# A change to a kernel

A Trainium2 kernel in raw Bass. Each change is traced through the code before it is run; then its result is given, and at the end why.

## The inputs

From the reference program:

~~~python
D_MODEL = 1024
BATCH = 1
SEQ = 1024
DEPTH = 1
DEC_BATCH = 8
DEC_SEQ = 8
PAST_LEN = 2048
PAGE_SIZE = 128
N_HEADS = 8
HEAD_DIM = 64
ATT_WIDTH = N_HEADS * HEAD_DIM
IDX_HEADS = 8
IDX_DIM = 64
TOPK_MAX = 256
Q_BLOCK = 128
HG_HEADS = 4
HG_DK = 128
HG_DV = 128
HG_QK_WIDTH = HG_HEADS * HG_DK
HG_WIDTH = HG_HEADS * HG_DV
HG_CHUNK = 64
PLE_DIM = 256
RMS_EPS = 1e-6
IN_SPLITS = (ATT_WIDTH, ATT_WIDTH, ATT_WIDTH, ATT_WIDTH, IDX_HEADS * IDX_DIM, IDX_DIM, IDX_HEADS, HG_QK_WIDTH, HG_QK_WIDTH, HG_WIDTH, HG_WIDTH, D_MODEL, D_MODEL)
N_IN = sum(IN_SPLITS)
kernel_name = "hybrid_dsa_hgrn2_gated_merge_step"
_drawn_inputs = setup_inputs
def setup_inputs(seed: int = 0) -> dict:
    key = jax.random.key(seed)
    ks = jax.random.split(key, 24)
    n_pages = PAST_LEN // PAGE_SIZE
    n_used = DEC_BATCH * n_pages
    n_phys = n_used + n_used // 4
    def nrm(k, shape, scale):
        return jax.random.normal(k, shape, jnp.float32) * scale
    perm = jax.random.permutation(ks[0], n_phys)
    page_table = perm[:n_used].reshape(DEC_BATCH, n_pages).astype(jnp.int32)
    lb_noise = nrm(ks[1], (DEPTH + 1, HG_QK_WIDTH), 0.3)
    hgrn_lb_logits = lb_noise.at[DEPTH].add(1.0)
    return {
        "x_prompt": nrm(ks[2], (BATCH, SEQ, D_MODEL), 1.0),
        "x_sample": nrm(ks[3], (DEC_BATCH, DEC_SEQ, D_MODEL), 1.0),
        "p_prompt": nrm(ks[4], (DEPTH, BATCH, SEQ, PLE_DIM), 1.0),
        "p_sample": nrm(ks[5], (DEPTH, DEC_BATCH, DEC_SEQ, PLE_DIM), 1.0),
        "cache_k": nrm(ks[6], (DEPTH, n_phys, PAGE_SIZE, N_HEADS, HEAD_DIM), 1.0),
        "cache_v": nrm(ks[7], (DEPTH, n_phys, PAGE_SIZE, N_HEADS, HEAD_DIM), 1.0),
        "cache_kidx": nrm(ks[8], (DEPTH, n_phys, PAGE_SIZE, IDX_DIM), 1.0),
        "state_hgrn": nrm(ks[9], (DEPTH, DEC_BATCH, HG_HEADS, HG_DK, HG_DV), 0.5),
        "page_table": page_table,
        "g_pre": 1.0 + nrm(ks[10], (DEPTH, D_MODEL), 0.05),
        "g_post": 1.0 + nrm(ks[11], (DEPTH, D_MODEL), 0.05),
        "w_in": nrm(ks[12], (DEPTH, D_MODEL, N_IN), D_MODEL ** -0.5),
        "hgrn_lb_logits": hgrn_lb_logits,
        "hgrn_norm_g": 1.0 + nrm(ks[13], (DEPTH, HG_DV), 0.05),
        "w_branch_a": nrm(ks[14], (DEPTH, ATT_WIDTH, D_MODEL), ATT_WIDTH ** -0.5),
        "w_branch_b": nrm(ks[15], (DEPTH, HG_WIDTH, D_MODEL), HG_WIDTH ** -0.5),
        "w_out": nrm(ks[16], (DEPTH, D_MODEL, D_MODEL), D_MODEL ** -0.5),
        "w_ple_gate": nrm(ks[17], (DEPTH, D_MODEL, D_MODEL), D_MODEL ** -0.5),
        "w_ple_proj": nrm(ks[18], (DEPTH, PLE_DIM, D_MODEL), PLE_DIM ** -0.5),
    }
def setup_inputs(seed=0):
    import zlib
    import numpy as np
    out = dict(_drawn_inputs(seed))
    spreads = {}
    factors = {}
    for name, (base, spread) in spreads.items():
        noise = np.random.default_rng([zlib.crc32(name.encode()), seed]).standard_normal(out[name].shape)
        drawn = base * np.exp(spread * noise) if base else spread * noise
        out[name] = jnp.asarray(drawn.astype(out[name].dtype))
    for name, factor in factors.items():
        out[name] = (out[name] * factor).astype(out[name].dtype)
    return out
~~~

## The kernel

This version passes the check below. Parts that the changes do not touch are left out, as marked.

~~~python
import concourse.bass as bass
from concourse import mybir
from contextlib import ExitStack
fp32 = mybir.dt.float32
bf16 = mybir.dt.bfloat16
f32r = mybir.dt.float32r
i32 = mybir.dt.int32
u8 = mybir.dt.uint8
ALU = mybir.AluOpType
ACT = mybir.ActivationFunctionType
AX = mybir.AxisListType
P = 128
D = 1024
KD = D // P
SEQ, BS, TS = 1024, 8, 8
NS = BS * TS
NT = SEQ + NS
QT = SEQ // P
TILES = QT + 1
H, HD = 8, 64
AW = H * HD
HP = AW // P
TOPK = 256
FIRST_SEL = TOPK // P
HH = 4
# ... lines 26 to 32 left out
WC = 256
NW = 2
TC = 384
LEVELS = 7
O_Q, O_K, O_V, O_GA, O_QI, O_KI = 0, 512, 1024, 1536, 2048, 2560
O_WI, O_HQ, O_HF, O_HV, O_HG, O_MA, O_MB = 2624, 2632, 3144, 3656, 4168, 4680, 5704
KIW = O_HQ - O_KI
def rows_of(i):
    return P if i < QT else NS
def hybrid_layer(nc, x_p, x_s, p_p, p_s, ck, cv, cki, st, pt, g_pre, g_post, w_in, lbl, hg_g, w_a, w_b, w_o,
                 w_pg, w_pp, y_p, y_s, k_p, v_p, ki_p, s_p, k_s, v_s, ki_s, s_s):
    with ExitStack() as ctx:
# ... lines 45 to 59 left out
        ident = take(128)
        identb = take(64).bitcast(bf16)
# ... lines 62 to 73 left out
        lb = take(HH)
        omlb = take(HH)
# ... lines 76 to 78 left out
        stat = take(5)
# ... lines 80 to 85 left out
        HN = top[0]
        hnT = take(KD * NT).rearrange("p (k t) -> p k t", k=KD)
        hn_lo = rounded("hn_lo", HN, KD, NT)
        Y = top[0]
        hn_hi = rounded("hn_hi", Y, KD, NT)
# ... lines 91 to 95 left out
        W0 = top[0]
        wbuf = [take(KD * WC).rearrange("p (k n) -> p k n", k=KD) for _ in range(NW)]
        Z = top[0]
        moff = [P * i * (i + 1) // 2 for i in range(QT + 1)]
        def at(start):
            place = [start]
            def here(words):
                a = place[0]
                place[0] += words
                return place_at(a, words)
            return here
# ... lines 107 to 124 left out
        NGB = 3
        xm = at(Z)
        gb = [xm(NT) for _ in range(NGB)]
        zt = [xm(NT) for _ in range(2)]
        ZM = Z + 5 * NT
        mb_p = xm(moff[QT] // 2).bitcast(bf16)
# ... lines 131 to 147 left out
        qT = at(Z)(HP * NT).rearrange("p (k t) -> p k t", k=HP)
        attT = qT
        assert HP * NT <= 5 * NT
        xq = at(ZS)
        KT = xq(HP * NT).rearrange("p (k t) -> p k t", k=HP)
        VN = xq(TILES * AW).rearrange("p (i n) -> p i n", i=TILES)
        KN = VN
        xe = at(YW)
        NPP = 3
# ... lines 157 to 170 left out
        outm = xf(P)
        smx, (snm, srs, sri) = xf(8), [xf(1) for _ in range(3)]
# ... lines 173 to 199 stand in the diff
        xn = at(ZS + HP * NT + TILES * AW)
        gl = [xn(NT), xn(NT), at(Z + HP * NT)(NT)]
        mixT = at(ZS)(KD * NT).rearrange("p (k t) -> p k t", k=KD)
        xo = at(Y + HH * NT)
# ... lines 204 to 219 left out
        slots = []
        def t_slots(name, mat, kc, c0, n, b0=0):
            for c in range(c0, c0 + n, WC):
                units.append((mat, kc, c, WC))
                for half in range(2):
                    slots.append((name, "T", len(units) - 1, half, b0 + (c - c0) // P + half))
        def n_slots(name, mat, c0, n):
            for c in range(c0, c0 + n, WC):
                units.append((mat, KD, c, min(WC, c0 + n - c)))
                for half in range(2):
                    slots.append((name, "N", len(units) - 1, half, c - c0))
        seg = {}
        mark = 0
        def segment(name):
            nonlocal mark
            seg[name] = (mark, len(slots))
            mark = len(slots)
        units.append((w_in, KD, O_KI, KIW))
        slots.append(("ki", "T", 0, 0, 0))
        t_slots("qi", w_in, KD, O_QI, AW)
# ... lines 240 to 245 stand in the diff
        t_slots("q", w_in, KD, O_Q, AW)
        n_slots("k", w_in, O_K, AW)
        segment("qk")
# ... lines 249 to 268 stand in the diff
            return PS[:, 512 * b:512 * (b + 3)]
        T_CHUNKS = [(0, TC), (TC, TC), (2 * TC, NT - 2 * TC)]
        def t_parts(n, dst):
            ps = slot_ps(n)
            two = ps[:, 0:1024].rearrange("p (j t) -> p j t", j=2)[:, :, 0:TC]
            return [(two, dst[:, 0:2 * TC].rearrange("p (j t) -> p j t", j=2)),
                    (ps[:, 1024:1024 + NT - 2 * TC], dst[:, 2 * TC:NT])]
        def qi_pieces(n):
            ps, blk = slot_ps(n), slots[n][4]
# ... lines 278 to 283 left out
        def bank(b, n=1):
            return PS[:, 512 * b:512 * (b + n)]
# ... lines 286 to 289 left out
        NA = len(att_steps)
# ... lines 291 to 308 left out
        def side(view, g, l, right):
            t0, t1 = tokens(g)
            half = 1 << l
            v = view[:, :, t0:t1].rearrange("p h (n b) -> p h n b", b=2 * half)
            return v[:, :, :, half:] if right else v[:, :, :, 0:half]
        def decay(g, l, right):
            t0, t1 = tokens(g)
            half = 1 << l
# ... lines 317 to 334 left out
        def sem(name):
            if name not in made:
                made[name] = ctx.enter_context(nc.semaphore(name))
            return made[name]
        free_sem = {(e, par): sem(f"slot_free_{e}{par}") for e in ("act", "dve") for par in range(2)}
        def freed(n):
            e = "act" if slots[n][0] in FREED_BY_ACT else "dve"
            k = sum((s_[0] in FREED_BY_ACT) == (e == "act") for s_ in slots[n % 2:n + 1:2])
            return free_sem[e, n % 2], k
        def filled(n):
            u = slots[n][2]
            if unit_end[u] == n:
                return sem("unit_used"), u + 1
            return sem("slot_full"), sum(unit_end[s__[2]] != m_ for m_, s__ in enumerate(slots[:n + 1]))
# ... lines 349 to 352 left out
            def run(ins, s_):
                count[s_.name] = count.get(s_.name, 0) + 1
                ins.then_inc(s_, 1)
                eng.wait_ge(s_, count[s_.name])
# ... lines 357 to 359 left out
        def smp_keep(eng, run, copy, e):
            kind, b, x = e
# ... lines 362 to 378 left out
                eng.wait_ge(sem("smp_out"), b + 1)
# ... lines 380 to 397 left out
        def _(sp):
# ... lines 399 to 401 left out
                sp.dma_start(o, i).then_inc(sem("stored"), 16)
# ... lines 403 to 413 left out
            def units_to(n):
                nonlocal nu
                for u in range(nu, min(n, len(units))):
                    mat, kc, c, w = units[u]
                    if u >= NW:
                        sp.wait_ge(*raw_free(u - NW))
                    sp.dma_start(wbuf[u % NW][:, 0:kc, 0:w],
                                 mat[0].rearrange("(k p) n -> p k n", p=P)[:, :, c:c + w])\
                      .then_inc(sem(f"unit_load{u % NW}"), 16)
                nu = max(nu, n)
            for i in range(1, TILES):
# ... lines 425 to 428 left out
                sp.dma_start(xt[i % 3][0:rows_of(i), :], x_rows(i)).then_inc(sem(f"x_load{i % 3}"), 16)
            units_to(3)
            sp.wait_ge(sem("small_load"), 16 * 5)
            for b in range(0, BS, 2):
                idx_load(sp, b)
                if b == 0:
                    units_to(seg_unit["gates"] + 1)
                    sp.wait_ge(sem("ring_free"), 2)
                    store(ki_p[0, 0].rearrange("(i p) d -> p i d", p=P), kiN[:, 0:QT, 0:64])
# ... lines 438 to 465 stand in the diff
                    if n >= NKP:
# ... lines 467 to 473 stand in the diff
            def gates_to(m):
                nonlocal ngl
                for g in range(ngl, min(m, len(back))):
                    if g >= NGL:
                        u = g - NGL + 1
# ... lines 479 to 489 stand in the diff
                if b + 2 < BS:
                    sp.dma_start(S0[b % 2], st[0, b + 2].rearrange("h k v -> k h v"))\
                      .then_inc(sem(f"state_load{b % 2}"), 16)
            sp.wait_ge(sem("hg_state"), QT)
            store(s_p[0, 0].rearrange("h k v -> k h v"), S[QT % 2])
            gates_to(2 * HP)
            sp.wait_ge(sem("gated"), HH)
            sp.wait_ge(sem("stored"), 16 * stores)
# ... lines 498 to 505 left out
            sp.wait_ge(sem("unit_used"), len(units))
# ... lines 507 to 513 left out
            for i in range(TILES):
                sp.wait_ge(sem("out_y"), i + 1)
                r = rows_of(i)
                dst = y_p[0, P * i:P * i + P, :] if i < QT else y_s.rearrange("b t d -> (b t) d")
# ... lines 518 to 523 left out
            sp.wait_ge(sem("stored"), 16 * stores)
        @block.gpsimd
        def _(pool):
# ... lines 527 to 566 left out
                        pool.wait_ge(sem("unit_used"), u - 1)
# ... lines 568 to 591 left out
            for i in range(FIRST_SEL):
                v = mb_p[:, moff[i]:moff[i + 1]]
                run(nc.gpsimd.memset(v, 0.0), s_)
# ... lines 595 to 608 stand in the diff
                run(nc.gpsimd.memset(lm_f, 0.0), s_)
                right = m[:, :, half:blk]
                run(nc.gpsimd.memset(right, 1.0), s_)
                nb = P // blk
# ... lines 613 to 618 left out
            run(nc.gpsimd.memset(stat[0:1, 4:5], 0.0), sem("halvings_done"))
            pool.wait_ge(sem("att_pv"), NA)
            pool.wait_ge(sem("stored"), 16 * 6)
            for n in range(BS * NPG):
# ... lines 623 to 631 stand in the diff
                    run(nc.gpsimd.tensor_tensor(kl, kl, decay(g, l, True), ALU.mult), sem("hg_keys"))
            for k in range(HP):
                pool.wait_ge(sem(f"gate_load{k % NGL}"), 16 * (k // NGL + 1))
                run(nc.gpsimd.tensor_tensor(attT[:, k, :], attT[:, k, :], gl[k % NGL], ALU.mult), sem("att_gated"))
# ... lines 636 to 642 left out
        def _(pe):
            mm = nc.tensor.matmul
            tr = nc.tensor.transpose
            pe.wait_ge(sem("first_consts"), 1)
            def do_slots(name):
                for n in range(*seg[name]):
                    kind, layout, u, half, blk = slots[n]
                    mat, kc, c, w = units[u]
                    if u < SPLIT:
                        pe.wait_ge(sem("w_split"), u + 1)
# ... lines 653 to 659 stand in the diff
                        pe.wait_ge(sem("gated"), HH)
                    ps = slot_ps(n)
                    steps = [(k, wt, xt_) for k in range(kc) for wt, xt_ in terms]
                    if layout == "T":
                        for j, (t0, tn) in enumerate(T_CHUNKS):
                            for m, (k, wt, xt_) in enumerate(steps):
                                last = mm(ps[0:min(w, P), 512 * j:512 * j + tn],
                                          wt[:, k, P * half:min(w, P * half + P)],
                                          xt_[:, k, t0:t0 + tn], start=m == 0, stop=m == len(steps) - 1)
                    else:
                        for j, i in enumerate(range(6 * half, min(6 * half + 6, TILES))):
                            r = rows_of(i)
                            for m, (k, wt, xt_) in enumerate(steps):
                                last = mm(ps[0:r, WC * j:WC * j + w], xt_[:, k, P * i:P * i + r], wt[:, k, 0:w],
                                          start=m == 0, stop=m == len(steps) - 1)
                    if unit_end[u] == n:
                        last.then_inc(sem("unit_used"), 1)
                    else:
                        last.then_inc(sem("slot_full"), 1)
# ... lines 679 to 751 left out
            for n in range(seg["qk"][1] - 2, seg["qk"][1]):
                pe.wait_ge(*freed(n))
            for i in range(TILES):
# ... lines 755 to 758 left out
                for k in range(HP):
                    last = tr(o[:, k, 0:r], KN[0:r, i, P * k:P * k + P], ident[0:r, 0:r])
                last.then_inc(sem("k_turned"), 1)
            do_slots("v")
# ... lines 763 to 786 stand in the diff
                if n >= 1:
                    pe.wait_ge(sem("att_pkept"), n)
                o = bank(4, 2)
                for j in range(i + 1):
                    last = tr(o[:, P * j:P * j + P], Pp[n % NPP][:, P * j:P * j + P], ident)
                last.then_inc(sem("att_pturned"), 1)
            def pv(n):
                i, h = att_steps[n]
                pe.wait_ge(sem("att_pkept"), n + 1)
                if n // 2 >= 2:
                    pe.wait_ge(sem("att_out"), n // 2 - 1)
                p0 = 64 * (h % 2)
                o = bank(6 + (n // 2) % 2)
                for j in range(i + 1):
# ... lines 801 to 813 stand in the diff
            def ring2(kind, b, x):
                r = ring_no[kind, b, x]
# ... lines 816 to 818 left out
            for kind, b, x in smp_plan:
# ... lines 820 to 863 left out
                else:
                    pe.wait_ge(sem("smp_outm"), b + 1)
# ... lines 866 to 876 stand in the diff
                if n >= 3:
                    pe.wait_ge(sem("hg_pairs_kept"), n - 2)
                o = four(bank(n % 3))
# ... lines 880 to 885 stand in the diff
                        pe.wait_ge(sem("hg_q"), q_no[l, g] + 1)
                    if l >= 1:
# ... lines 888 to 894 stand in the diff
                    pe.wait_ge(sem("hg_kd_kept"), n)
                o = four(bank(1))
                for h in range(HH):
                    last = tr(o[0:r, h, :], hk[:, h, t], ident)
# ... lines 899 to 902 left out
                    pe.wait_ge(sem("hg_state"), i - 1)
# ... lines 904 to 907 left out
            def chunk_out(i):
                t = slice(P * i, P * i + P)
                pe.wait_ge(sem("hg_state"), i) if i else pe.wait_ge(sem("hg_state_zero"), 1)
                if i >= 2:
# ... lines 912 to 918 stand in the diff
                pe.wait_ge(sem(f"state_load{b % 2}"), 16 * (b // 2 + 1))
                o = four(bank(0))
# ... lines 921 to 927 left out
                    pe.wait_ge(sem("hg_sstate"), b - 1)
                pe.wait_ge(sem("hg_values"), b + 1)
                u_ = four(bank(2 if b % 2 else 7))
                for h in range(HH):
                    last = mm(u_[:, h, :], KdS[0:NS, h, :], hvm[b % 2][0:NS, P * h:P * h + P], start=True, stop=True)
                last.then_inc(sem("hg_supdate"), 1)
            pe.wait_ge(sem("hg_q"), len(q_no))
# ... lines 935 to 941 stand in the diff
                if i + 1 < QT:
# ... lines 943 to 948 left out
            pe.wait_ge(sem("hg_state"), QT)
            pe.wait_ge(sem("hg_sstate"), BS)
            for h in range(HH):
                pe.wait_ge(sem("hn_squares"), h + 1)
# ... lines 953 to 1005 left out
        def _(act):
# ... lines 1007 to 1025 left out
            def keep(n):
                kind, layout, u, half, blk = slots[n]
                act.wait_ge(*filled(n))
                f = free_sem["act", n % 2]
                ps = slot_ps(n)
                if layout == "T":
                    dst = {"q": qT}[kind]
                    (p0, d0), (p1, d1) = t_parts(n, dst[:, blk, :])
                    run(A(d0, p0, ACT.Copy), ch)
                    run(A(d1, p1, ACT.Copy), f)
                    return
                dst = {"k": KN, "v": VN, "hv": hv}[kind]
                w = units[u][3]
                v = ps.rearrange("p (j n) -> p j n", n=WC)
                if half == 0:
                    run(A(dst[:, 0:6, blk:blk + w], v[:, 0:6, 0:w], ACT.Copy), f)
                else:
                    run(A(dst[:, 6:QT, blk:blk + w], v[:, 0:QT - 6, 0:w], ACT.Copy), ch)
                    run(A(dst[0:NS, QT, blk:blk + w], v[0:NS, QT - 6, 0:w], ACT.Copy), f)
# ... lines 1045 to 1072 left out
            run(A(Wm[0:NS, :], o[0:NS, 0:NS], ACT.Copy), sem("ring_free"))
            for m, (i, c, h) in enumerate(idx_steps):
# ... lines 1075 to 1078 left out
                run(A(rel[m % NREL][:, 0:w], o[:, 0:w], ACT.Relu, scale=HD ** -0.5), sem("ring_free"))
            act.wait_ge(sem("idx_summed"), NI)
            m = 0
            for b in range(BS):
                for c in range(4):
# ... lines 1084 to 1087 left out
                    run(A(kiTc[64:128, 512 * c:512 * c + 512], o[0:64, :], ACT.Copy), sem("ring_free"))
                for c, w in chunks_s:
# ... lines 1090 to 1092 left out
                    run(A(rel[m % NREL][0:NS, 0:w], o[0:NS, 0:w], ACT.Relu, scale=HD ** -0.5), sem("ring_free"))
                    m += 1
# ... lines 1095 to 1116 stand in the diff
                keep(n)
            for i in range(TILES):
                r = rows_of(i)
                act.wait_ge(sem("k_turned"), i + 1)
                o = bank(6 + i % 2).rearrange("p (k t) -> p k t", k=HP)
                run(A(KT[:, :, P * i:P * i + r], o[:, :, 0:r], ACT.Copy), sem("k_kept"))
            act.wait_ge(sem("stored"), 16 * 4)
            for n in range(*seg["v"]):
                keep(n)
            def att_keep(k):
                i, h = att_steps[2 * k]
                act.wait_ge(sem("att_pv"), 2 * k + 2)
                run(A(attT[:, h // 2, P * i:P * i + P], bank(6 + k % 2)[:, 0:P], ACT.Copy), sem("att_out"))
            for n in range(NA + 3):
                if n < NA:
                    i, h = att_steps[n]
                    nk = P * (i + 1)
                    act.wait_ge(sem("att_max"), n + 1)
                    if n == 0:
                        act.wait_ge(sem("unit_used"), SPLIT)
                    if n >= NPP:
                        act.wait_ge(sem("att_pturned"), n - NPP + 1)
                    run(A(Pp[n % NPP][:, 0:nk], bank(2 * (n % 2), 2)[:, 0:nk], ACT.Exp, bias=nm[:, n % 4:n % 4 + 1],
                          scale=HD ** -0.5, accum_out=rsum[:, n % 4:n % 4 + 1]), sem("att_exp"))
                if 2 <= n < NA + 2:
# ... lines 1142 to 1145 left out
                    run(A(PTp[n % 2][:, 0:i + 1, :],
                          bank(4, 2).rearrange("p (j t) -> p j t", t=P)[:, 0:i + 1, :], ACT.Copy), sem("att_pkept"))
# ... lines 1148 to 1151 left out
            for e in smp_plan:
                kind, b, x = e
                if kind == "S" and x == 4:
                    act.wait_ge(sem("smp_max"), b + 1)
                    if b >= 1:
                        act.wait_ge(sem("smp_pturned"), n_pch * b)
                    run(A(Psm, PS[:, 0:SK], ACT.Exp, bias=snm, scale=HD ** -0.5, accum_out=srs), sem("smp_exp"))
# ... lines 1159 to 1190 stand in the diff
                if 2 <= i < QT:
                    act.wait_ge(sem("hg_update"), i - 1)
                dst = KdN[i % 2] if i < QT else KdS
                run(A(dst[0:r, :, :], four(bank(1))[0:r, :, :], ACT.Copy), sem("hg_kd_kept"))
            keep_keys(0, QT)
            keep_keys(1, 0)
            for i in range(QT):
# ... lines 1198 to 1200 left out
                run(A(oT[:, :, P * i:P * i + P], four(bank(3 + i % 2)), ACT.Copy), sem("hg_out_kept"))
            act.wait_ge(sem("hg_sout"), 1)
            run(A(oT[:, :, SEQ:NT], four(bank(0))[:, :, 0:NS], ACT.Copy), sem("hg_last_kept"))
            act.wait_ge(sem("hg_state"), QT)
            act.wait_ge(sem("hg_sstate"), BS)
            def rescale(h):
                act.wait_ge(sem("hn_sum"), h + 1)
                if h >= 2:
                    act.wait_ge(sem("gated"), h - 1)
                (p0, d0), (p1, d1) = t_parts(h, gt[h % 2])
                run(A(d0, p0, ACT.Ln, scale=1.0 / P, bias=epst), ch)
                run(A(d1, p1, ACT.Ln, scale=1.0 / P, bias=epst), sem("hn_mean"))
# ... lines 1213 to 1216 left out
                run(A(sg[h % 2], oT[:, h, :], ACT.Square), sem("hn_squares"))
# ... lines 1218 to 1242 left out
        def _(dve):
# ... lines 1244 to 1270 left out
            run(V.tensor_scalar(omlb, lb, -1.0, 1.0, ALU.mult, ALU.add), sem("omlb_ready"))
# ... lines 1272 to 1285 left out
            for h in range(H):
                p0 = 64 * (h % 2)
# ... lines 1288 to 1294 left out
            for m, (i, c, h) in enumerate(idx_steps):
                w = min(512, P * (i + 1) - c)
                dve.wait_ge(sem("ring_free"), 4 + m + 1)
                dst = isc_p[:, ioff[i] + c:ioff[i] + c + w]
# ... lines 1299 to 1329 left out
            def bias(j):
# ... lines 1331 to 1340 left out
                dst = mb_p[:, moff[i]:moff[i + 1]] if i < QT else mb_s[0:NS, :]
# ... lines 1342 to 1350 left out
            for n in range(NA + 1):
                if n < NA:
                    i, h = att_steps[n]
                    nk, q = P * (i + 1), n % 4
                    dve.wait_ge(sem("att_scores"), n + 1)
                    run(V.tensor_reduce(mx[:, q:q + 1], bank(2 * (n % 2), 2)[:, 0:nk], AX.X, ALU.max), ch)
                    run(V.tensor_scalar(nm[:, q:q + 1], mx[:, q:q + 1], -HD ** -0.5, None, ALU.mult), sem("att_max"))
                if 1 <= n <= NA:
                    i, h = att_steps[n - 1]
                    nk, q = P * (i + 1), (n - 1) % 4
                    dve.wait_ge(sem("att_exp"), n)
                    run(V.reciprocal(rinv[:, q:q + 1], rsum[:, q:q + 1]), ch)
                    p_ = Pp[(n - 1) % NPP][:, 0:nk]
# ... lines 1364 to 1366 left out
            for h in range(H):
                p0 = 64 * (h % 2)
                src = qT[p0:p0 + 64, h // 2, SEQ:NT].rearrange("p (b q) -> p b q", b=BS)
                run(V.tensor_copy(Qz[p0:p0 + 64, h // 2, :, h % 2, :], src), ch if h < H - 1 else sem("queries_spread"))
            for kind, b, x in smp_plan:
                if kind == "S":
# ... lines 1373 to 1375 left out
                    if x == 4:
# ... lines 1377 to 1379 left out
                        run(V.tensor_scalar(snm, snm, -HD ** -0.5, None, ALU.mult), sem("smp_max"))
                elif (kind, b, x) in ring_no and ring_no[kind, b, x] % 2:
                    smp_keep(dve, run, V.tensor_copy, (kind, b, x))
                elif kind == "V":
                    dve.wait_ge(sem("smp_exp"), b + 1)
                    run(V.reciprocal(sri, srs), ch)
                    dve.wait_ge(sem("smp_pv"), b + 1)
                    if b >= 1:
# ... lines 1388 to 1416 stand in the diff
                    run(V.tensor_tensor(hq[:, :, t], hq[:, :, t], dec[:, :, t], ALU.mult), sem("hg_q"))
                else:
                    q = side(hq, g, l - 1, True)
                    run(V.tensor_tensor(q, q, decay(g, l - 1, False), ALU.mult), sem("hg_q"))
            def collect(l, i):
                r = rows_of(i)
# ... lines 1423 to 1429 stand in the diff
                    return
                half = 1 << l
                cols = [v.rearrange("p h (n b) -> p h n b", b=2 * half)[:, :, :, half:]
                        for v in (a_, levelm[0:r, l, :, 0:r], o)]
                run(V.copy_predicated(*cols), sem("hg_pairs_kept"))
            for l in [-1] + list(range(LEVELS)):
# ... lines 1436 to 1442 stand in the diff
                run(V.tensor_scalar(hvm[b % 2][0:NS, :], hv[0:NS, QT, :], b_of[0:NS, b:b + 1], None, ALU.mult),
                    sem("hg_values"))
            values(0)
            values(1)
            for i in range(QT):
# ... lines 1448 to 1451 left out
                for h in range(HH):
                    run(V.scalar_tensor_tensor(out=S[(i + 1) % 2][:, h, :], in0=S[i % 2][:, h, :],
                                               scalar=G[LEVELS][:, h, i:i + 1], in1=u_[:, h, :], op0=ALU.mult,
                                               op1=ALU.add), ch if h < HH - 1 else sem("hg_state"))
# ... lines 1456 to 1460 left out
                for h in range(HH):
                    run(V.scalar_tensor_tensor(out=S1[b % 2][:, h, :], in0=S0[b % 2][:, h, :],
                                               scalar=G[3][:, h, SEQ // TS + b:SEQ // TS + b + 1], in1=u_[:, h, :],
                                               op0=ALU.mult, op1=ALU.add), ch if h < HH - 1 else sem("hg_sstate"))
# ... lines 1465 to 1472 left out
                run(V.tensor_tensor(oT[:, h, :], oT[:, h, :], gl[g % NGL], ALU.mult), sem("gated"))
# ... lines 1474 to 1476 left out
            for g, n in enumerate(range(*seg["merge"]), 2 * HP):
                kind, _l, _u, half, blk = slots[n]
# ... lines 1479 to 1529 left out
~~~

## The check

Each version is built for the chip and then run in the instruction-level simulator with its race detector on. The run must end, and the outputs must be finite and agree with the reference within bounds. A version can fail by a data race, a semaphore race, a deadlock, NaN or inf, wrong values, a read of memory that it has not written, or a refusal by the build. The simulator fills memory that was never written with NaN and refuses most reads of bytes that still belong to an earlier tile.

## Change 1, to the kernel above

~~~diff
--- before.py
+++ after.py
@@ -173,27 +173,29 @@
         C = HH * P
         def four(a):
             return a.rearrange("p (h t) -> p h t", h=HH)
-        hk, hv = KT, VN
-        xg = at(Y)
+        dec, hv = KT, VN
+        xg = at(HN)
         hq = xg(HH * NT).rearrange("p (k t) -> p k t", k=HH)
-        oT = hq
-        dec = xg(HH * NT).rearrange("p (k t) -> p k t", k=HH)
-        xd = at(Y + 2 * HH * NT + 2 * NT)
+        hk = xg(HH * NT).rearrange("p (k t) -> p k t", k=HH)
+        xd = at(Y)
+        oT = xd(HH * NT).rearrange("p (k t) -> p k t", k=HH)
+        Am = xd(QT * C + HH * NS)
+        Ap = Am[:, 0:QT * C].rearrange("p (i h t) -> p i h t", i=QT, h=HH)
+        As = Am[:, QT * C:].rearrange("p (h t) -> p h t", h=HH)
+        S = [four(xd(C)) for _ in range(2)]
+        KdN = [four(xd(C)) for _ in range(2)]
+        KdS = four(xd(C))
         G = [dec]
         for l in range(LEVELS):
             n = (NT if l < 3 else SEQ) >> (l + 1)
             G.append(xd(HH * n).rearrange("p (h n) -> p h n", h=HH))
-        assert Y + 2 * HH * NT + 2 * NT + 2 * HH * NT <= W0 + HH * NT
-        xa_ = at(HN)
-        Am = xa_(TILES * C).rearrange("p (i h t) -> p i h t", i=TILES, h=HH)
-        S = [four(xa_(C)) for _ in range(2)]
-        KdN = [four(xa_(C)) for _ in range(2)]
-        KdS = four(xa_(C))
+        hvT = xd(HH * NT).rearrange("p (k t) -> p k t", k=HH)
         xh = at(ZM)
         S0 = [four(xh(C)) for _ in range(2)]
         hvm = [xh(C) for _ in range(2)]
         S1 = [four(xh(C)) for _ in range(2)]
         xs_ = at(Y + 2 * HH * NT)
+        assert Y + 2 * HH * NT + 4 * NT <= W0
         sg = [xs_(NT) for _ in range(2)]
         gt = [xs_(NT) for _ in range(2)]
         NGL = 3
@@ -240,6 +242,9 @@
         segment("idx")
         t_slots("ga", w_in, KD, O_GA, AW)
         t_slots("hg", w_in, KD, O_HG, AW)
+        t_slots("hq", w_in, KD, O_HQ, AW)
+        t_slots("hf", w_in, KD, O_HF, AW)
+        t_slots("hv", w_in, KD, O_HV, AW)
         t_slots("ma", w_in, KD, O_MA, D)
         t_slots("mb", w_in, KD, O_MB, D)
         segment("gates")
@@ -249,20 +254,25 @@
         n_slots("v", w_in, O_V, AW)
         segment("v")
         SPLIT = len(units)
-        t_slots("hf", w_in, KD, O_HF, AW)
-        t_slots("hq", w_in, KD, O_HQ, AW)
-        n_slots("hv", w_in, O_HV, AW)
-        segment("hgrn")
         for c in range(0, D, WC):
             t_slots("ya", w_a, HP, c, WC, c // P)
             t_slots("yb", w_b, HP, c, WC, c // P)
         segment("merge")
-        FREED_BY_ACT = {"ki", "q", "k", "v", "hf", "hv", "ga", "hg", "ma", "mb"}
-        gate_base = {"ga": 0, "hg": HP, "ma": 2 * HP, "mb": 2 * HP + KD}
-        gates_d = nc.dram_tensor("gates_scratch", (2 * HP + 2 * KD, P, NT), fp32, kind="Internal").ap()
+        FREED_BY_ACT = {"ki", "q", "k", "v", "hq", "hf", "hv", "ga", "hg", "ma", "mb"}
+        slab, n_slabs = {}, 0
+        for kind, n in (("ga", HP), ("hg", HP), ("ma", KD), ("mb", KD), ("hq", HH), ("hk", HH), ("f", HH), ("hv", HH)):
+            slab[kind] = n_slabs
+            n_slabs += n
+        gates_d = nc.dram_tensor("gates_scratch", (n_slabs, P, NT), fp32, kind="Internal").ap()
+        kept_rows = []
+        for n in range(*seg["gates"]):
+            kind = slots[n][0]
+            kept_rows += [(n, "hk"), (n, "f")] if kind == "hf" else [(n, kind)]
+        NK = len(kept_rows)
+        SILU = ("ga", "hg", "hq")
         back = list(range(2 * HP))
         unit_end = {s_[2]: n for n, s_ in enumerate(slots)}
-        back += [gate_base["m" + slots[n][0][1]] + slots[n][4] for n in range(*seg["merge"])]
+        back += [slab["m" + slots[n][0][1]] + slots[n][4] for n in range(*seg["merge"])]
         seg_unit = {name: slots[a][2] for name, (a, b) in seg.items()}
         def slot_ps(n):
             b = 3 * (n % 2)
@@ -438,28 +448,32 @@
                     store(ki_s[0].rearrange("b t d -> (b t) d"), kiN[0:NS, QT, 0:64])
             units_to(seg_unit["gates"] + 1)
             n_silu = 0
-            for g, n in enumerate(range(*seg["gates"])):
-                kind, _l, u, half, blk = slots[n]
+            for g, (n, kind) in enumerate(kept_rows):
+                _k, _l, u, half, blk = slots[n]
                 units_to(u + 2)
-                if kind in ("ga", "hg"):
+                if kind in SILU:
                     n_silu += 1
                     sp.wait_ge(sem("gate_silu"), n_silu)
+                elif kind in ("hk", "f"):
+                    sp.wait_ge(sem("hk_ready" if kind == "hk" else "f_ready"), blk + 1)
                 else:
                     sp.wait_ge(*freed(n))
-                sp.dma_start(gates_d[gate_base[kind] + blk], gb[g % NGB]).then_inc(sem(f"gate_stored{g % NGB}"), 16)
-            units_to(seg_unit["hgrn"])
+                sp.dma_start(gates_d[slab[kind] + blk], gb[g % NGB]).then_inc(sem(f"gate_stored{g % NGB}"), 16)
+            units_to(SPLIT)
             for n in (seg["qk"][1] - 1, seg["qk"][1] - 2):
                 sp.wait_ge(*freed(n))
             store(k_p[0, 0].rearrange("(i p) h d -> p i (h d)", p=P), KN[:, 0:QT, :])
             store(k_s[0].rearrange("b t h d -> (b t) (h d)"), KN[0:NS, QT, :])
-            units_to(seg_unit["hgrn"] + 1)
             for n in (seg["v"][1] - 1, seg["v"][1] - 2):
                 sp.wait_ge(*freed(n))
             store(v_p[0, 0].rearrange("(i p) h d -> p i (h d)", p=P), VN[:, 0:QT, :])
             store(v_s[0].rearrange("b t h d -> (b t) (h d)"), VN[0:NS, QT, :])
-            sp.wait_ge(sem("hn_whole"), 1)
+            sp.wait_ge(sem("unit_used"), SPLIT)
             for b in range(NGB):
-                sp.wait_ge(sem(f"gate_stored{b}"), 16 * len(range(b, 2 * HP + 2 * KD, NGB)))
+                sp.wait_ge(sem(f"gate_stored{b}"), 16 * len(range(b, NK, NGB)))
+            for h in range(HH):
+                sp.dma_start(hk[:, h, :], gates_d[slab["hk"] + h]).then_inc(sem("hg_rows"), 16)
+                sp.dma_start(hq[:, h, :], gates_d[slab["hq"] + h]).then_inc(sem("hg_rows"), 16)
             for kind, b, x in smp_plan:
                 if kind == "K":
                     n = b * NPG + x
@@ -467,7 +481,10 @@
                         sp.wait_ge(sem("kpage_turned"), n - NKP + 1)
                     page_load(sp, kpage[n % NKP], ck, b, x, sem(f"kpage_load{n % NKP}"))
             sp.wait_ge(sem("smp_out"), BS)
-            units_to(seg_unit["hgrn"] + 2)
+            for h in range(HH):
+                sp.dma_start(dec[:, h, :], gates_d[slab["f"] + h]).then_inc(sem("hg_decay_rows"), 16)
+            for h in range(HH):
+                sp.dma_start(hvT[:, h, :], gates_d[slab["hv"] + h]).then_inc(sem("hg_value_rows"), 16)
             for b in range(2):
                 sp.dma_start(S0[b], st[0, b].rearrange("h k v -> k h v")).then_inc(sem(f"state_load{b}"), 16)
             ngl = 0
@@ -479,11 +496,9 @@
                         sp.wait_ge(*((sem("att_gated"), u) if u <= HP else (sem("gate_used"), u - HP)))
                     sp.dma_start(gl[g % NGL], gates_d[back[g]]).then_inc(sem(f"gate_load{g % NGL}"), 16)
                 ngl = max(ngl, m)
+            gates_to(NGL)
+            sp.wait_ge(sem("hv_turned"), TILES)
             units_to(seg_unit["merge"] + NW)
-            for b in range(NGB):
-                sp.wait_ge(sem(f"gate_stored{b}"), 16 * len(range(b, 2 * HP + 2 * KD, NGB)))
-            sp.wait_ge(sem("unit_used"), seg_unit["merge"])
-            gates_to(NGL)
             for b in range(BS):
                 sp.wait_ge(sem("hg_sstate"), b + 1)
                 sp.dma_start(s_s[0, b].rearrange("h k v -> k h v"), S1[b % 2]).then_inc(sem(f"state_stored{b % 2}"), 16)
@@ -595,14 +610,14 @@
                 run(nc.gpsimd.affine_select(out=v, in_=v, compare_op=ALU.is_ge, fill=-BIG, base=P * i,
                                             pattern=[[-1, P * (i + 1)]], channel_multiplier=1),
                     s_ if i < FIRST_SEL - 1 else sem("causal_bias"))
-            for g, n in enumerate(range(*seg["gates"])):
+            n_silu = 0
+            for g, (n, kind) in enumerate(kept_rows):
                 split_to(slots[n][2] + 2)
-                if slots[n][0] in ("ga", "hg"):
+                if kind in SILU:
                     pool.wait_ge(*freed(n))
-                    run(nc.gpsimd.tensor_tensor(gb[g % NGB], gb[g % NGB], zt[g % 2], ALU.mult), sem("gate_silu"))
+                    run(nc.gpsimd.tensor_tensor(gb[g % NGB], gb[g % NGB], zt[n_silu % 2], ALU.mult), sem("gate_silu"))
+                    n_silu += 1
             split_to(SPLIT)
-            pool.wait_ge(sem("unit_used"), SPLIT)
-            run(nc.gpsimd.tensor_tensor(hnT, hn_hi.bitcast(fp32), hn_lo.bitcast(fp32), ALU.add), sem("hn_whole"))
             for l in range(LEVELS):
                 half, blk = 1 << l, 2 << l
                 m = lm_f.rearrange("p (n b) -> p n b", b=blk)
@@ -623,9 +638,10 @@
                 if n >= NVP:
                     pool.wait_ge(sem("vpage_used"), n - NVP + 1)
                 page_load(pool, vpage[n % NVP], cv, n // NPG, n % NPG, sem(f"vpage_load{n % NVP}"))
-            pool.wait_ge(sem("hk_ready"), HH)
+            pool.wait_ge(sem("hg_decay_rows"), 16 * HH)
             for l in range(LEVELS):
-                pool.wait_ge(sem("hg_decay"), l + 1)
+                if l >= 1:
+                    pool.wait_ge(sem("hg_decay"), l)
                 for g in groups_at(l):
                     pool.wait_ge(sem("hg_pairs"), pair_no[l, groups[g][1] - 1] + 1)
                     kl = side(hk, g, l, False)
@@ -653,7 +669,7 @@
                         terms = [(w_hi[u % 2], hn_hi), (w_lo[u % 2], hn_hi), (w_hi[u % 2], hn_lo)]
                     else:
                         pe.wait_ge(sem(f"unit_load{u % NW}"), 16 * (u // NW + 1))
-                        terms = [(wbuf[u % NW], {"ya": attT, "yb": oT}.get(kind, hnT))]
+                        terms = [(wbuf[u % NW], {"ya": attT, "yb": oT}[kind])]
                     if n >= 2:
                         pe.wait_ge(*freed(n - 2))
                     if kind == "yb":
@@ -763,24 +779,28 @@
             for n in range(seg["v"][1] - 2, seg["v"][1]):
                 pe.wait_ge(*freed(n))
             pe.wait_ge(sem("k_kept"), TILES)
-            def scores(n):
+            def scores_of_two(n):
                 i, h = att_steps[n]
+                nk = P * (i + 1)
                 if n >= 2:
-                    pe.wait_ge(sem("att_exp"), n - 1)
+                    pe.wait_ge(sem("att_exp"), n)
                 if h == 0:
                     if i >= FIRST_SEL:
                         pe.wait_ge(sem("topk_bias"), i - FIRST_SEL + 1)
                     else:
                         pe.wait_ge(sem("causal_bias"), 1)
-                p0 = 64 * (h % 2)
-                o = bank(2 * (n % 2), 2)
-                nk = P * (i + 1)
                 for c in range(0, nk, 512):
                     w = min(512, nk - c)
-                    mm(o[:, c:c + w], qT[p0:p0 + 64, h // 2, P * i:P * i + P], KT[p0:p0 + 64, h // 2, c:c + w],
-                       start=True, stop=False)
-                    last = mm(o[:, c:c + w], identb, mb_p[:, moff[i] + c:moff[i] + c + w], start=False, stop=True)
-                last.then_inc(sem("att_scores"), 1)
+                    for e in range(2):
+                        p0 = 64 * e
+                        mm(bank(2 * e, 2)[:, c:c + w], qT[p0:p0 + 64, h // 2, P * i:P * i + P],
+                           KT[p0:p0 + 64, h // 2, c:c + w], start=True, stop=False)
+                for e in range(2):
+                    for c in range(0, nk, 512):
+                        w = min(512, nk - c)
+                        last = mm(bank(2 * e, 2)[:, c:c + w], identb, mb_p[:, moff[i] + c:moff[i] + c + w],
+                                  start=False, stop=True)
+                    last.then_inc(sem("att_scores"), 1)
             def turn_p(n):
                 i, h = att_steps[n]
                 pe.wait_ge(sem("att_normed"), n + 1)
@@ -801,13 +821,16 @@
                     last = mm(o[p0:p0 + 64, 0:P], VN[:, j, HD * h:HD * h + HD], PTp[n % 2][:, j, :],
                               start=j == 0, stop=j == i)
                 last.then_inc(sem("att_pv"), 1)
-            for n in range(NA + 3):
+            for n in range(0, NA + 4, 2):
                 if n < NA:
-                    scores(n)
-                if 2 <= n <= NA + 1:
+                    scores_of_two(n)
+                if 2 <= n < NA + 2:
                     turn_p(n - 2)
-                if n >= 3:
+                if 4 <= n:
                     pv(n - 3)
+                if 2 <= n < NA + 2:
+                    turn_p(n - 1)
+                    pv(n - 2)
             pe.wait_ge(sem("att_out"), NA // 2)
             pe.wait_ge(sem("queries_spread"), 1)
             pe.wait_ge(sem("topk_bias"), NJ)
@@ -866,11 +889,7 @@
                     mm(ring2(kind, b, x)[:, 0:HP * TS], outm, row_of, start=True, stop=True).then_inc(sem("smp_out"), 1)
             for r in range(len(ring_no) - 2, len(ring_no)):
                 pe.wait_ge(*ring_kept(r))
-            pe.wait_ge(sem("hn_whole"), 1)
-            do_slots("hgrn")
-            for n in range(seg["hgrn"][1] - 2, seg["hgrn"][1]):
-                pe.wait_ge(*freed(n))
-            pe.wait_ge(sem("hk_ready"), HH)
+            pe.wait_ge(sem("hg_rows"), 16 * 2 * HH)
             def pairs(l, i):
                 r, t = rows_of(i), slice(P * i, P * i + rows_of(i))
                 n = pair_no[l, i]
@@ -880,6 +899,14 @@
                 for h in range(HH):
                     last = mm(o[0:r, h, 0:r], hk[:, h, t], hq[:, h, t], start=True, stop=True)
                 last.then_inc(sem("hg_pairs"), 1)
+            def turn_values(i):
+                r, t = rows_of(i), slice(P * i, P * i + rows_of(i))
+                if i >= 2:
+                    pe.wait_ge(sem("hv_kept"), i - 1)
+                o = four(bank(3 + i % 2))
+                for h in range(HH):
+                    last = tr(o[0:r, h, :], hvT[:, h, t], ident)
+                last.then_inc(sem("hv_turned"), 1)
             for l in [-1] + list(range(LEVELS)):
                 for g in groups_at(l):
                     if l >= 0:
@@ -888,7 +915,12 @@
                         pe.wait_ge(sem("hg_keys"), k_no[l, g] + 1)
                     for i in range(*groups[g]):
                         pairs(l, i)
+                if l < 0:
+                    pe.wait_ge(sem("hg_value_rows"), 16 * HH)
+                    for i in range(TILES):
+                        turn_values(i)
             pe.wait_ge(sem("hg_pairs_kept"), NPAIR)
+            pe.wait_ge(sem("hv_kept"), TILES)
             def turn_keys(n, i):
                 r, t = rows_of(i), slice(P * i, P * i + rows_of(i))
                 if n >= 1:
@@ -912,7 +944,7 @@
                     pe.wait_ge(sem("hg_out_kept"), i - 1)
                 o = four(bank(3 + i % 2))
                 for h in range(HH):
-                    mm(o[:, h, :], hv[:, i, P * h:P * h + P], Am[:, i, h, :], start=True, stop=False)
+                    mm(o[:, h, :], hv[:, i, P * h:P * h + P], Ap[:, i, h, :], start=True, stop=False)
                     last = mm(o[:, h, :], S[i % 2][:, h, :], hq[:, h, t], start=False, stop=True)
                 last.then_inc(sem("hg_out"), 1)
             def sample_state(b):
@@ -935,7 +967,7 @@
             pe.wait_ge(sem("hg_keys"), len(k_no))
             turn_keys(0, QT)
             for h in range(HH):
-                mm(four(bank(0))[:, h, 0:NS], hv[0:NS, QT, P * h:P * h + P], Am[0:NS, QT, h, 0:NS], start=h == 0,
+                mm(four(bank(0))[:, h, 0:NS], hv[0:NS, QT, P * h:P * h + P], As[0:NS, h, :], start=h == 0,
                    stop=False, skip_group_check=True)
             turn_keys(1, 0)
             for i in range(QT):
@@ -1095,22 +1127,39 @@
             act.wait_ge(sem("idx_weighed"), 5 * BS)
             run(A(isc_s[0:NS, :], PS[0:NS, 0:SK], ACT.Copy), sem("idx_sample_kept"))
             act.wait_ge(sem("stored"), 16 * 2)
-            for g, n in enumerate(range(*seg["gates"])):
+            act.wait_ge(sem("omlb_ready"), 1)
+            n_silu = 0
+            for g, (n, kind) in enumerate(kept_rows):
+                h, f = slots[n][4], free_sem["act", n % 2]
                 act.wait_ge(*filled(n))
                 if g >= NGB:
                     act.wait_ge(sem(f"gate_stored{g % NGB}"), 16 * (g // NGB))
                 (p0, d0), (p1, d1) = t_parts(n, gb[g % NGB])
-                run(A(d0, p0, ACT.Sigmoid), ch)
-                silu = slots[n][0] in ("ga", "hg")
-                run(A(d1, p1, ACT.Sigmoid), ch if silu else free_sem["act", n % 2])
-                if silu:
-                    if g >= 2:
-                        act.wait_ge(sem("gate_silu"), g - 1)
-                    (p0, d0), (p1, d1) = t_parts(n, zt[g % 2])
+                if kind == "hv":
                     run(A(d0, p0, ACT.Copy), ch)
-                    run(A(d1, p1, ACT.Copy), free_sem["act", n % 2])
+                    run(A(d1, p1, ACT.Copy), f)
+                elif kind == "hk":
+                    run(A(d0, p0, ACT.Sigmoid, scale=-1.0), ch)
+                    run(A(d1, p1, ACT.Sigmoid, scale=-1.0), ch)
+                    run(A(gb[g % NGB], gb[g % NGB], ACT.Copy, scale=omlb[:, h:h + 1]), sem("hk_ready"))
+                elif kind == "f":
+                    run(A(d0, p0, ACT.Sigmoid), ch)
+                    run(A(d1, p1, ACT.Sigmoid), f)
+                    run(A(gb[g % NGB], gb[g % NGB], ACT.Identity, scale=omlb[:, h:h + 1], bias=lb[:, h:h + 1]),
+                        sem("f_ready"))
+                else:
+                    silu = kind in SILU
+                    run(A(d0, p0, ACT.Sigmoid), ch)
+                    run(A(d1, p1, ACT.Sigmoid), ch if silu else f)
+                    if silu:
+                        if n_silu >= 2:
+                            act.wait_ge(sem("gate_silu"), n_silu - 1)
+                        (p0, d0), (p1, d1) = t_parts(n, zt[n_silu % 2])
+                        run(A(d0, p0, ACT.Copy), ch)
+                        run(A(d1, p1, ACT.Copy), f)
+                        n_silu += 1
             for b in range(NGB):
-                act.wait_ge(sem(f"gate_stored{b}"), 16 * len(range(b, 2 * HP + 2 * KD, NGB)))
+                act.wait_ge(sem(f"gate_stored{b}"), 16 * len(range(b, NK, NGB)))
             for n in range(*seg["qk"]):
                 if slots[n][0] == "k":
                     act.wait_ge(sem("topk_bias"), NJ)
@@ -1159,32 +1208,10 @@
                 elif e in ring_no and ring_no[e] % 2 == 0:
                     smp_keep(act, run, lambda o, i: A(o, i, ACT.Copy), e)
             act.wait_ge(sem("smp_out"), BS)
-            a0 = seg["hgrn"][0]
-            for n in range(a0, a0 + HH):
-                h = slots[n][4]
-                act.wait_ge(*filled(n))
-                for p_, d_ in t_parts(n, dec[:, h, :]):
-                    run(A(d_, p_, ACT.Sigmoid), ch)
-                (p0, d0), (p1, d1) = t_parts(n, hk[:, h, :])
-                run(A(d0, p0, ACT.Sigmoid, scale=-1.0), ch)
-                run(A(d1, p1, ACT.Sigmoid, scale=-1.0), free_sem["act", n % 2])
-            act.wait_ge(sem("omlb_ready"), 1)
-            for h in range(HH):
-                run(A(hk[:, h, :], hk[:, h, :], ACT.Copy, scale=omlb[:, h:h + 1]), sem("hk_ready"))
-            gated = 0
-            def gate_sig(n):
-                nonlocal gated
-                act.wait_ge(*filled(n))
-                if gated >= 2:
-                    act.wait_ge(sem("sig_used"), gated - 1)
-                (p0, d0), (p1, d1) = t_parts(n, sg[gated % 2])
-                run(A(d0, p0, ACT.Sigmoid), ch)
-                run(A(d1, p1, ACT.Sigmoid), sem("sig_ready"))
-                gated += 1
-            for n in range(a0 + HH, a0 + 2 * HH):
-                gate_sig(n)
-            for n in range(a0 + 2 * HH, seg["hgrn"][1]):
-                keep(n)
+            for i in range(TILES):
+                r = rows_of(i)
+                act.wait_ge(sem("hv_turned"), i + 1)
+                run(A(hv[0:r, i, :], bank(3 + i % 2)[0:r, :], ACT.Copy), sem("hv_kept"))
             def keep_keys(n, i):
                 r = rows_of(i)
                 act.wait_ge(sem("hg_kd_turned"), n + 1)
@@ -1388,29 +1415,12 @@
                         dve.wait_ge(sem("smp_out"), b)
                     run(V.scalar_tensor_tensor(out=outm, in0=bank(7)[:, 0:P], scalar=sri, in1=head_of, op0=ALU.mult,
                                                op1=ALU.mult), sem("smp_outm"))
-            a0 = seg["hgrn"][0]
-            gated = 0
-            def gate(n, dst):
-                nonlocal gated
-                dve.wait_ge(sem("sig_ready"), gated + 1)
-                s_parts = t_parts(n, sg[gated % 2])
-                for j, (p_, d_) in enumerate(t_parts(n, dst)):
-                    run(V.tensor_tensor(d_, p_, s_parts[j][1], ALU.mult), free_sem["dve", n % 2] if j else ch)
-                run(V.memset(stat[0:1, 1:2], 0.0), sem("sig_used"))
-                gated += 1
-            for h in range(HH):
-                dve.wait_ge(*freed(a0 + h))
-                run(V.tensor_scalar(dec[:, h, :], dec[:, h, :], omlb[:, h:h + 1], lb[:, h:h + 1], ALU.mult, ALU.add),
-                    ch if h < HH - 1 else sem("hg_decay"))
-            for n in range(a0 + HH, a0 + 2 * HH):
-                gate(n, hq[:, slots[n][4], :])
-            for l in range(LEVELS):
+            dve.wait_ge(sem("smp_out"), BS)
+            run(V.memset(S[0], 0.0), sem("hg_state_zero"))
+            def decays(l):
                 n = G[l + 1].shape[2]
                 two = G[l][:, :, 0:2 * n].rearrange("p h (n two) -> p h n two", two=2)
                 run(V.tensor_tensor(G[l + 1], two[:, :, :, 0], two[:, :, :, 1], ALU.mult), sem("hg_decay"))
-            for n in range(seg["hgrn"][1] - 2, seg["hgrn"][1]):
-                dve.wait_ge(*freed(n))
-            run(V.memset(S[0], 0.0), sem("hg_state_zero"))
             def scale(l, g):
                 if l == 0:
                     t = slice(*tokens(g))
@@ -1423,7 +1433,7 @@
                 n = pair_no[l, i]
                 dve.wait_ge(sem("hg_pairs"), n + 1)
                 o = four(bank(n % 3))[0:r, :, 0:r]
-                a_ = Am[0:r, i, :, 0:r]
+                a_ = Ap[:, i, :, :] if i < QT else As[0:NS, :, :]
                 if l < 0:
                     run(V.tensor_tensor(a_, o, ident[0:r, 0:r].unsqueeze(1).broadcast_to([r, HH, r]), ALU.mult),
                         sem("hg_pairs_kept"))
@@ -1436,7 +1446,12 @@
                 for g in groups_at(l):
                     for i in range(*groups[g]):
                         collect(l, i)
+                    if l < 0 and g == 0:
+                        dve.wait_ge(sem("hg_decay_rows"), 16 * HH)
                     scale(l + 1, g)
+                if 0 <= l + 1 < LEVELS:
+                    decays(l + 1)
+            dve.wait_ge(sem("hv_kept"), TILES)
             def values(b):
                 if b >= 2:
                     dve.wait_ge(sem("hg_supdate"), b - 1)
~~~

### Trace

Step 1. Hunks in the diff's order.
- Layout: `dec` moves to `KT`. `hq`, `hk` go to `HN`. `oT`, `Am`, `S`, `KdN`, `KdS`, `G`, `hvT` are stacked from `Y`. `sg`, `gt` stay at `Y + 2*HH*NT`.
- Slots: hq, hf, hv join the gates segment as "T" slots; the hgrn segment goes.
- Tables: `slab`, `kept_rows`, `NK`, `SILU`.
- SP: spills more rows, reloads them with `hg_rows`, `hg_decay_rows`, `hg_value_rows`, calls `gates_to(NGL)` earlier, and waits `hv_turned`.
- Pool: counts `n_silu`; `hn_whole` and its wait on `unit_used` go; the decay waits change.
- PE: the dict lookup, `scores_of_two` in banks 0-3, a new att loop, `turn_values` in banks 3 and 4, `Ap`/`As`.
- ACT: new kinds in the gate loop, `hv_kept`; the hgrn projections go.
- DVE: gating goes; `decays(l)` is interleaved; `hv_kept` wait.

Step 2. Words from `Y`, with HH=4, NT=1088, C=512.
- `oT` is 0..4352.
- `Am` is 8*512 + 4*64 = 4352 words, so 4352..8704.
- `S[0]` is 8704..9216 and `S[1]` 9216..9728.
- `KdN` is 9728..10752 and `KdS` 10752..11264.
- `G[1..7]` are 4*(544+272+136+64+32+16+8) = 4288 words, so 11264..15552.
- `hvT` is 15552..19904.
- `sg[0]` is 8704..9792, `sg[1]` 9792..10880, `gt` 10880..13056.

The old assert gave W0 >= Y+15232, so the new one (13056) holds. `sg[0]` covers all of `S[0]`, from the same start; step 8 takes that up.

Step 3. Spilled rows. The slots are ga 4, hg 4, hq 4, hf 4 (two rows each), hv 4, ma 8, mb 8, so NK = 40 and n_slabs = 4+4+8+8+16 = 40.

At g=3, ACT waits `gate_stored0` for 16, which is one complete store of that buffer. For hf slot 0, g=12 is "hk": sigmoid(-x), scaled by `omlb`, then `hk_ready` 1. At g=13 "f" frees the slot once and raises `f_ready` to 1. SP waits `blk + 1` on each. The free count stays one per slot, as `freed` assumes.

Does `zt` get reused early? At n_silu=2, ACT waits `gate_silu` 1, and Pool reads `zt[n_silu % 2]` with the same index. At n_silu=11 the wait is 10. This closes. `lb` and `omlb` are covered by `omlb_ready`.

Step 4. Attention, PE loop.
- n=0 scores 0 and 1. Step 0 uses banks 0-1 and step 1 uses banks 2-3.
- n=2 waits `att_exp` 2, scores 2 and 3, turns 0, turns 1 (after `att_pkept` 1), then does pv(0).
- n=4 waits `att_exp` 4. ACT's exp(3) needs `att_pturned` 1, already given. Then come turn 2, pv(1), turn 3, pv(2).
- n=6 reaches pv(4), which waits `att_out` 1; that needs pv(0) and pv(1), both earlier.
- n=NA does turn NA-2, pv(NA-3), turn NA-1, pv(NA-2). n=NA+2 does pv(NA-1).

Each PV runs once and no printed wait is circular. Each pair of open groups lies in separate banks, and by the Trainium skill's page on PSUM a starting matmul clears only its own bank, so the later mask additions accumulate.

Step 5. Reloads. SP waits `unit_used` SPLIT and all 40 stores before reading `gates_d`. `hk` and `hq` overwrite `hn_lo`, whose PE readers ended with SPLIT. `hg_rows` reaches 8*16 = 128, the full amount that PE awaits. `dec` enters `KT` after `smp_out` BS. DVE waits `hg_decay_rows` 64 before `scale(0, 0)`, and Pool waits the same value. Level 1 on Pool waits `hg_decay` 1, raised by `decays(0)`, which makes G[1]. The count matches.

Step 6. `hvT` can overlay `wbuf`. SP waits `hv_turned` TILES before `units_to(seg_unit["merge"] + NW)`, so merge weights land after the nine transposes. `turn_values(2)` waits `hv_kept` 1 before bank 3 returns, and ACT reads bank 3+i%2 in step. PE waits `hv_kept` TILES before `chunk_out` uses those banks again. Shapes: `o[0:64, h, :]` for the sample tile, `hv[0:64, 8, :]` on the copy. Legal.

Step 7. Removed wait on Pool: `unit_used` SPLIT before `memset(lm_f, 0.0)`. The place of `lm_f` is left out, so whether it meets a live weight buffer cannot be settled here. SP's old `hn_whole` wait is replaced by `unit_used` SPLIT before page loads, which covers `hn_hi` readers.

Step 8. Back to `S[0]` and `sg[0]`. SP prints:
`sp.wait_ge(sem("hg_state"), QT)`
`store(s_p[0, 0].rearrange("h k v -> k h v"), S[QT % 2])`
QT=8, so the DMA reads `S[0]`, Y+8704..9216. It starts only after `hg_state` 8, and after SP's loop over eight sample states.

Who writes these words next? ACT prints `act.wait_ge(sem("hg_state"), QT)`, `act.wait_ge(sem("hg_sstate"), BS)`, then `run(A(sg[h % 2], oT[:, h, :], ACT.Square), sem("hn_squares"))`. At h=0 that writes Y+8704..9792, all of `S[0]`.

Is there an edge from the store's completion to ACT? The store raises `stored`. SP waits `16 * stores` only later, after `gated` HH, and `gated` itself depends on the Square. The last printed ACT wait on `stored` is 16*4, before the v slots. The first Square for h=0 needs nothing from SP after that. The gate loads `gl` feed Pool's multiply of `attT` and DVE's multiply, and the first Square waits for neither.

Before the change `S` lay at `HN`, apart from `sg`, and ACT's waits on DVE's two state semaphores sufficed for `G` under `gt`. The unchanged lines just before the Square are left out; no printed line there orders the store.

Step 9. Does the engines' order help? ACT and SP are separate queues, and the Trainium skill's DMA page says only the full completion increment proves that a transfer has finished. The store is issued at about the moment ACT starts squaring, so its read and ACT's write are unordered, and `s_p` could receive squared outputs.

Step 10. Other overlaps: `sg[1]` and `gt` cover `S[1]`, `KdN`, `KdS` and `G`, whose PE and DVE readers ended by `hg_state` QT and `hg_sstate` BS, except PE's last `chunk_out`, which reads `S[1]` and is covered by ACT's own wait for `hg_out`. These close. `S1`, read by DMA, lies at `ZM`, outside `sg`.

Step 11. Weighing. The attention reorder, spill counts and reloads close. The `lm_f` place stays open as a possibility only. The store of the final prompt state from `S[0]` against ACT's Square into `sg[0]` has no printed ordering on any schedule, so the forecast is a data race on SBUF reported by the detector. A hidden wait is the only escape.

Verdict before the run: it fails with a data race (chance of passing: 10 in 100).

### Result

The version failed with a data race.

~~~text
RaceCondition: Single-core race (core 0)
WRITE(buf134_192) without proper synchronization with prior op READ(buf115_173) that updates stored to 112, but this WRITE only waited on stored >= 96. The prior op is SDMA packets on HWDGE queue of SP (qSPDynamicHW) engines 0,1,2,3,4,5,6,7,8,9,10,11,12,13,14,15 (#316 on engine 0).
Prior Instruction I-3259 :  SP DMACopy wait:S[hg_state]>=8 out=[dt.float32@out_5_dram_set:[[128, 128], [16384, 4], [1, 128]]] in=[dt.float32@buf115_173_set:[[512, 128], [128, 4], [1, 128]]] queue=qSPDynamicHW mode=Copy oob_is_err=True cce_op=AluOpType.bypass single_packet=False ant_dge_precooked=True  update:S[stored]+=16
Current Instruction I-18543 : ACT Activation wait:S[hg_sstate]>=8 out=[dt.float32@buf134_192_set:[[1088, 128], [1, 1088]]] in=[dt.float32@buf113_171_set:[[4352, 128], [1, 1088]], 0, 1, 0] func=ActivationFunctionType.Square  update:S[hn_squares]++1
~~~

## Trying a fix

Steps 8 and 9 found this fault. The DMA in the message is `store(s_p...)` from `S[0]`, the seventh store, which raises `stored` to 112. The write is ACT's first Square, into `sg[0]` on the same words, ordered only behind `stored` 96 and needing 112.

~~~diff
--- before.py
+++ after.py
@@ -1231,4 +1231,5 @@
             act.wait_ge(sem("hg_state"), QT)
             act.wait_ge(sem("hg_sstate"), BS)
+            act.wait_ge(sem("stored"), 16 * 7)
             def rescale(h):
                 act.wait_ge(sem("hn_sum"), h + 1)
~~~

The new wait puts every Square behind the full completion of the state store. It cannot close a circle: SP issues that store after `hg_sstate` and `hg_state`, before it waits `gated`. The count 112 is the message's own, and later output stores come after SP's own wait for it. The risk is a second fault, hidden so far, in the merge, where the changed layout meets `mixT`, the gate loads and left-out output buffers. Chance of passing: 80 in 100.

The patched version passed the check.

The run confirms that the added wait, `act.wait_ge(sem("stored"), 16 * 7)`, closes the race and a deadlock does not follow; the feared second fault did not show. It was not run on a chip. The patch cures the fault: the reused words stay, and only the overlap of ACT's first Square with the state store is given up. Placing `S[0]` outside `sg` would be another place to mend.

## Why change 1 failed

The rule is on the Trainium skill's DMA page: only the full completion increment shows that a transfer has finished. ACT's waits on `hg_state` and `hg_sstate` order its Square after the engines that made and used the state, but not after the DMA that reads it.

Before the change `S` lay in the `HN` region, apart from `sg`, so the lines needed no wait on that store. A chip could therefore write squared values to `s_p`; not run.

The trace in hindsight. The forecast was right. Step 8 decided it, from the shared offset 8704 and the missing wait on the store, with step 9 giving the DMA rule.

Step 10 is false in "`sg[1]` and `gt` cover `S[1]`": `S[1]` is 9216..9728, inside `sg[0]` (8704..9792). `sg[1]` (9792..10880) covers parts of `KdN` and `KdS`. Its claim that these overlaps close is unaffected. Step 6 counts "nine transposes": there are nine calls of `turn_values`, each with `HH` = 4 transposes and one increment of `hv_turned`, so the wait for `TILES` still covers them all.

Step 8 rested partly on left-out lines before the Square. The message settles that they hold no sufficient wait. Its sentence that the first Square "needs nothing from SP after that" is false if "that" is ACT's wait for 16*4: the Square waits for `hg_sstate`, which rests on the state loads that SP issues later. None of those is the completion of the `s_p` store, so the forecast stands. ACT's last printed wait on `stored` is for 64; the higher count in the message likely reached it by way of Pool's `pool.wait_ge(sem("stored"), 16 * 6)`.

Step 7's doubt about `lm_f` rested on a left-out address. The patched version touches neither `lm_f` nor its waits, and it passed, so the checker found no fault there.

To carry over. When a change moves buffers onto words that another buffer reuses, recompute each word range and look for every earlier access that may still be running there, outgoing DMAs included. A wait on the producer's semaphore, shared by the store and the next writer, does not order the two.
